# A change to a kernel

A Trainium2 kernel in Tile. Each change is traced through the code before it is run; then its result is given, and at the end why.

## The inputs

From the reference program:

~~~python
D_MODEL = 1024
BATCH = 1
SEQ = 1024
DEPTH = 1
DEC_BATCH = 8
DEC_SEQ = 16
PAST_LEN = 1024
CHUNK = 64
Q_BLOCK = 128
N_HEADS = 4
HEAD_DIM = 64
V_DIM = 2 * HEAD_DIM
ATTN_WIDTH = N_HEADS * V_DIM
CONV_WIDTH = D_MODEL - ATTN_WIDTH
MIX_WIDTH = ATTN_WIDTH + CONV_WIDTH
CONV_K = 31
QK_COLS = N_HEADS * 2 * HEAD_DIM
IN_COLS = 2 * QK_COLS + ATTN_WIDTH + 2 * CONV_WIDTH
D_FF = 4 * D_MODEL
N_MEM = 256
MEM_HEADS = 4
MEM_HEAD_DIM = 128
MEM_WIDTH = MEM_HEADS * MEM_HEAD_DIM
N_BUCKETS = 32
MAX_DISTANCE = 128
EPS = 1e-6
NEG_INF = -1e30
kernel_name = 'hybrid_diffattn_conformer_stream_step'
_drawn_inputs = setup_inputs
def setup_inputs(seed: int = 0) -> dict:
    key = jax.random.key(seed)
    ks = jax.random.split(key, 40)
    def nrm(k, shape, scale):
        return jax.random.normal(k, shape, jnp.float32) * scale
    def gain(k, shape):
        return 1.0 + 0.05 * jax.random.normal(k, shape, jnp.float32)
    return {
        'x_prompt': nrm(ks[0], (BATCH, SEQ, D_MODEL), 1.0),
        'x_sample': nrm(ks[1], (DEC_BATCH, DEC_SEQ, D_MODEL), 1.0),
        'cache_k': nrm(ks[2], (DEPTH, DEC_BATCH, PAST_LEN, N_HEADS, 2, HEAD_DIM), 1.0),
        'cache_v': nrm(ks[3], (DEPTH, DEC_BATCH, PAST_LEN, N_HEADS, V_DIM), 1.0),
        'cache_conv': nrm(ks[4], (DEPTH, DEC_BATCH, CONV_K - 1, CONV_WIDTH), 0.5),
        'cache_mem_k': nrm(ks[5], (DEPTH, DEC_BATCH, N_MEM, MEM_HEADS, MEM_HEAD_DIM), 1.0),
        'cache_mem_v': nrm(ks[6], (DEPTH, DEC_BATCH, N_MEM, MEM_HEADS, MEM_HEAD_DIM), 1.0),
        'mem_prompt': nrm(ks[7], (BATCH, N_MEM, D_MODEL), 1.0),
        'rel_table': nrm(ks[8], (N_BUCKETS, N_HEADS), 0.5),
        'g_mix': gain(ks[9], (DEPTH, D_MODEL)),
        'w_in': nrm(ks[10], (DEPTH, D_MODEL, IN_COLS), D_MODEL ** -0.5),
        'g_q': gain(ks[11], (DEPTH, HEAD_DIM)),
        'g_k': gain(ks[12], (DEPTH, HEAD_DIM)),
        'lam_vec': nrm(ks[13], (DEPTH, 4, HEAD_DIM), 0.1),
        'g_sub': gain(ks[14], (DEPTH, V_DIM)),
        'w_conv': nrm(ks[15], (DEPTH, CONV_K, CONV_WIDTH), CONV_K ** -0.5),
        'b_conv': nrm(ks[16], (DEPTH, CONV_WIDTH), 0.02),
        'ln_g': gain(ks[17], (DEPTH, CONV_WIDTH)),
        'ln_b': nrm(ks[18], (DEPTH, CONV_WIDTH), 0.02),
        'w_out': nrm(ks[19], (DEPTH, MIX_WIDTH, D_MODEL), MIX_WIDTH ** -0.5),
        'g_cross': gain(ks[20], (DEPTH, D_MODEL)),
        'g_mem': gain(ks[21], (DEPTH, D_MODEL)),
        'w_mq': nrm(ks[22], (DEPTH, D_MODEL, MEM_WIDTH), D_MODEL ** -0.5),
        'w_mk': nrm(ks[23], (DEPTH, D_MODEL, MEM_WIDTH), D_MODEL ** -0.5),
        'w_mv': nrm(ks[24], (DEPTH, D_MODEL, MEM_WIDTH), D_MODEL ** -0.5),
        'g_mq': gain(ks[25], (DEPTH, MEM_HEAD_DIM)),
        'g_mk': gain(ks[26], (DEPTH, MEM_HEAD_DIM)),
        'w_mo': nrm(ks[27], (DEPTH, MEM_WIDTH, D_MODEL), MEM_WIDTH ** -0.5),
        'g_ffn': gain(ks[28], (DEPTH, D_MODEL)),
        'w_ff1': nrm(ks[29], (DEPTH, D_MODEL, D_FF), D_MODEL ** -0.5),
        'w_ff2': nrm(ks[30], (DEPTH, D_FF, D_MODEL), D_FF ** -0.5),
    }
def setup_inputs(seed=0):
    import zlib
    import numpy as np
    out = dict(_drawn_inputs(seed))
    spreads = {}
    factors = {'lam_vec': 7.027, 'b_conv': 3.875, 'ln_b': 7.834, 'g_cross': 8.0, 'g_mq': 8.0}
    for name, (base, spread) in spreads.items():
        noise = np.random.default_rng([zlib.crc32(name.encode()), seed]).standard_normal(out[name].shape)
        drawn = base * np.exp(spread * noise) if base else spread * noise
        out[name] = __import__('jax').numpy.asarray(drawn.astype(out[name].dtype))
    for name, factor in factors.items():
        out[name] = (out[name] * factor).astype(out[name].dtype)
    return out
~~~

## The kernel

This version passes the check below. Parts that the changes do not touch are left out, as marked.

~~~python
# ... lines 1 to 5 stand in the diff
from concourse.masks import make_identity
from concourse._compat import with_exitstack
F32 = mybir.dt.float32
R32 = mybir.dt.float32r
AF = mybir.ActivationFunctionType
ALU = mybir.AluOpType
AX = mybir.AxisListType
PSUM = bass.MemoryType.PSUM
DRAM = bass.MemoryType.DRAM
P = 128
D = 1024
KT = D // P
NT = 9
NH = 4
EPS = 1e-6
# ... lines 21 to 23 left out
    (-255, -91, 15), (-90, -64, 14), (-63, -46, 13), (-45, -32, 12), (-31, -23, 11),
    (-22, -16, 10), (-15, -12, 9), (-11, -8, 8), (-7, -7, 7), (-6, -6, 6), (-5, -5, 5),
    (-4, -4, 4), (-3, -3, 3), (-2, -2, 2), (-1, -1, 1), (0, 0, 0), (1, 1, 17), (2, 2, 18),
    (3, 3, 19), (4, 4, 20), (5, 5, 21), (6, 6, 22), (7, 7, 23), (8, 11, 24), (12, 15, 25),
    (16, 22, 26), (23, 31, 27), (32, 45, 28), (46, 63, 29), (64, 90, 30), (91, 127, 31),
# ... lines 29 to 36 stand in the diff
def kernel_body(
    ctx: ExitStack, tc: tile.TileContext,
    x_prompt, x_sample, cache_k, cache_v, cache_conv, cache_mem_k, cache_mem_v, mem_prompt,
    rel_table, g_mix, w_in, g_q, g_k, lam_vec, g_sub, w_conv, b_conv, ln_g, ln_b, w_out,
    g_cross, g_mem, w_mq, w_mk, w_mv, g_mq, g_mk, w_mo, g_ffn, w_ff1, w_ff2,
    y_prompt, y_sample, k_prompt, v_prompt, conv_prompt, mem_k_prompt, mem_v_prompt,
    k_sample, v_sample, conv_sample,
):
    nc = tc.nc
    act, dve, pool, pe, sp = nc.scalar, nc.vector, nc.gpsimd, nc.tensor, nc.sync
    xf = [x_prompt[0, t * P:(t + 1) * P, :] for t in range(8)]
    xf.append(x_sample.rearrange("b t d -> (b t) d"))
    yf = [y_prompt[0, t * P:(t + 1) * P, :] for t in range(8)]
    yf.append(y_sample.rearrange("b t d -> (b t) d"))
    kf = [k_prompt[0, 0, t * P:(t + 1) * P].rearrange("t h m d -> t h (m d)") for t in range(8)]
    kf.append(k_sample[0].rearrange("b t h m d -> (b t) h (m d)"))
    vf = [v_prompt[0, 0, t * P:(t + 1) * P] for t in range(8)]
    vf.append(v_sample[0].rearrange("b t h e -> (b t) h e"))
    cst = ctx.enter_context(tc.tile_pool(name="cst", bufs=1))
    dram = ctx.enter_context(tc.tile_pool(name="dram", bufs=1, space=DRAM))
    wpool = ctx.enter_context(tc.tile_pool(name="wpool", bufs=WB))
    rpool = ctx.enter_context(tc.tile_pool(name="rpool", bufs=RB))
    small = ctx.enter_context(tc.tile_pool(name="small", bufs=4))
    def sm(w, tag, bufs=None):
# ... lines 61 to 68 stand in the diff
        raw = rpool.tile([P, 512], F32, name=name + "r", tag="r")
        for dst, src in dst_srcs:
            sp.dma_start(dst(raw), src)
        act.copy(u[:, 0, :n], raw[:, :n])
        nsplit[0] += 1
# ... lines 74 to 81 stand in the diff
        pe.matmul(out, ll, rh, start=False, stop=last)
    def split(dst_h, dst_l, ps, scale=None):
        if scale is None:
            act.copy(dst_h, ps)
            dve.tensor_sub(dst_l, ps, f32(dst_h))
        else:
            act.activation(dst_h, ps, AF.Copy, scale=scale)
            dve.scalar_tensor_tensor(out=dst_l, in0=ps, scalar=scale, in1=f32(dst_h),
# ... lines 90 to 95 stand in the diff
    ident = cst.tile([P, P], F32, name="ident")
    make_identity(nc, ident)
    neghalf = cst.tile([P, 8], F32, name="neghalf")
# ... lines 99 to 112 stand in the diff
    def load_x(t):
        xt = wk.tile([P, D], F32, name=f"x_{t}", tag="big", bufs=3)
        sp.dma_start(xt, xf[t])
        return xt
    xs = [load_x(t) for t in range(3)]
    NROW = 48
    NC_ = {}
    rows = wk.tile([P, 512], F32, name="rows", tag="zn", bufs=4)[:NROW, :P]
    r0 = 0
    for nm, src, n in (("g_mix", g_mix, 8), ("g_cross", g_cross, 8), ("g_mem", g_mem, 8),
                       ("g_ffn", g_ffn, 8), ("b_conv", b_conv, 4), ("ln_g", ln_g, 4),
                       ("ln_b", ln_b, 4), ("g_sub", g_sub, 1), ("g_mq", g_mq, 1)):
        sp.dma_start(rows[r0:r0 + n, :], src[0].rearrange("(k p) -> k p", p=P))
        NC_[nm] = r0
        r0 += n
    for nm, src in (("g_q", g_q), ("g_k", g_k)):
        NC_[nm] = r0
        for j in range(2):
            sp.dma_start(rows[r0:r0 + 1, j * 64:(j + 1) * 64], src)
        r0 += 1
    cols = cst.tile([P, NROW], F32, name="cols")
# ... lines 134 to 136 left out
    def col(nm, k=0):
        j = NC_[nm] + k
        return cols[:, j:j + 1]
    hT = [[None, None] for _ in range(3)]
    def norm_transpose(g):
        for j in range(3):
            t = 3 * g + j
            xt = xs[t]
            scr = rpool.tile([P, 512], F32, name=f"xs_{t}", tag="r")
            ms2 = sm(2, "msx2")
            for q in range(2):
                act.activation(scr, xt[:, q * 512:(q + 1) * 512], AF.Square, scale=1.0 / 32, accum_out=ms2[:, q:q + 1])
            ms = sm(1, "ms")
            pool.tensor_scalar(ms, ms2[:, 0:1], ms2[:, 1:2], EPS, op0=ALU.add, op1=ALU.add)
            rs = sm(1, "rs")
            rpow(rs, ms, 1)
            dve.tensor_scalar_mul(xt, xt, rs)
        for half in range(2):
            hT[g][half] = hp_.tile([P, 2, 4, 384], R32, name=f"h{g}_{half}", tag="hT")
            for kk in range(4):
                k = half * 4 + kk
                ps = bank("xT")
                for j in range(3):
                    pe.transpose(ps[:, j * P:(j + 1) * P], xs[3 * g + j][:, k * P:(k + 1) * P], ident)
# ... lines 161 to 228 stand in the diff
    for c in range(4):
# ... lines 230 to 236 stand in the diff
    dve.tensor_scalar_mul(gq, col("g_q"), -0.125)
    gqk = cst.tile([P, 1], F32, name="gqk")
    dve.tensor_mul(gqk, gq, col("g_k"))
    gmkb = cst.tile([P, P], F32, name="gmkb")
    sp.dma_start(gmkb, g_mk[0].partition_broadcast(P))
    lamb = wk.tile([P, 512], F32, name="lamb", tag="zn", bufs=4)[:, :256].rearrange("p (a d) -> p a d", a=4)
    sp.dma_start(lamb.rearrange("p a d -> p (a d)"),
                 lam_vec[0].rearrange("a d -> (a d)").partition_broadcast(P))
    lamp = wk.tile([P, 512], F32, name="lamp", tag="zn", bufs=4)[:, :128].rearrange("p (a d) -> p a d", a=2)
    dve.tensor_mul(lamp, lamb[:, 0::2, :], lamb[:, 1::2, :])
# ... lines 247 to 252 stand in the diff
    tabT = wk.tile([P, 512], F32, name="tabT", tag="zn", bufs=4)[:NH, :32]
    sp.dma_start(tabT, rel_table.rearrange("b h -> h b"))
    diag = wk.tile([P, 512], F32, name="diag", tag="zn", bufs=4)[:NH, :NDIAG]
    for lo, hi, b in BUCKETS:
        pool.tensor_copy(diag[:, lo + 255:hi + 256],
                         tabT[:, b:b + 1].broadcast_to([NH, hi - lo + 1]))
    dve.tensor_scalar(diag, diag, tabT[:, FAR:FAR + 1], -1.0, op0=ALU.subtract, op1=ALU.mult)
    ddiag = dram.tile([NH, NDIAG], F32, name="ddiag")
    sp.dma_start(ddiag, diag)
    brev = wk.tile([P, NH, 256], F32, name="brev", tag="big", bufs=3)
# ... lines 263 to 265 left out
    flip = wk.tile([P, 512], F32, name="flip", tag="zn", bufs=4)[:, :P]
# ... lines 267 to 269 left out
    bias = wk.tile([P, NH, 256], F32, name="bias", tag="big", bufs=3)
    dbias = dram.tile([16, NH, 256], F32, name="dbias")
# ... lines 272 to 282 left out
    selo = cst.tile([P, NH, 16], F32, name="selo")
# ... lines 284 to 295 left out
    mrow = wk.tile([P, 512], F32, name="mrow", tag="zn", bufs=4)[:, :64].rearrange("p (h q) -> p h q", h=NH)
    pool.memset(mrow, 0.0)
    pool.affine_select(out=mrow, in_=mrow, pattern=[[-32, NH], [-1, 16]], compare_op=ALU.not_equal, fill=1.0,
                       base=0, channel_multiplier=1)
    m0 = sm(1, "m0", 1)
# ... lines 301 to 378 stand in the diff
                dve.bn_aggr(out=mv, in_=st)
                ve = sm(1, "ve")
                pool.tensor_scalar_add(ve, mv[:, 1:2], EPS)
                rs = sm(1, "vrs")
                rpow(rs, ve, 1)
                x_ = wl.tile([P, 512], F32, name=f"xn{t}", tag="xn", bufs=3)
                dve.tensor_scalar(x_, ps, mv[:, 0:1], rs, op0=ALU.subtract, op1=ALU.mult)
                xn.append(x_)
                yield
            for ct in range(4):
                ps = bk("kT", f"cvT{g}_{ct}")
# ... lines 390 to 397 stand in the diff
                yield
    biasm, kSs, vss, qrs = {}, {}, {}, {}
    def load_bias(h):
        b = wk.tile([P, 512], F32, name=f"biasm{h}", tag="biasm", bufs=1)
        pool.memset(b[:, 0:256], 0.0)
        sp.dma_start(b[:, 256:512], dbm[:, h, :])
        biasm[h] = b
    def load_half(wi, h, c):
        r = wk.tile([P, 4, 2, 2, 64], F32, name=f"r{wi}_{h}_{c}", tag="rq", bufs=2)
        sp.dma_start(r.rearrange("p t m b d -> p t (m b d)"),
                     dq[wi][c * 512:(c + 1) * 512, h * 256:(h + 1) * 256].rearrange("(t p) c -> p t c", p=P))
        return r
    def prep_keys(h, kS, c):
        kr = load_half(1, h, c)
        for tp in range(2):
            ps = bk("tr", f"kst{h}_{c}_{tp}")
# ... lines 414 to 417 left out
            kk = slice(c * 512 + tp * 256, c * 512 + tp * 256 + 256)
# ... lines 419 to 423 left out
        vr = wk.tile([P, 4, P], F32, name=f"vr{h}_{c}", tag="rv", bufs=4)
# ... lines 425 to 427 left out
        ps = bk("tr", f"qst{h}_{pr}")
# ... lines 429 to 435 left out
    def attend(h, i, qs, kS, s0):
# ... lines 437 to 440 left out
        for m in range(2):
            pm = wk.tile([P, 1024], F32, name=f"p{h}_{i}_{m}", tag=f"p{m}", bufs=2 - m)
            mn = 3e38
            for lo, hi in ((0, c0), (c0, nk)):
# ... lines 445 to 451 left out
                add = biasm[h][:, 512 - n:512] if hi == nk else zero.broadcast_to([P, n])
# ... lines 453 to 459 left out
        cc = sm(1, "cc")
# ... lines 461 to 473 left out
    def pair_values(h, pr, wT, vs, s0):
# ... lines 475 to 487 left out
        ms = sm(2, "ms2")
# ... lines 489 to 519 left out
    def prompt_rest(h, i, st):
        pr = i // 2
        if i % 2 == 0:
            st["wT"] = [wk.tile([P, 2, 4, P], F32, name=f"wT{h}_{pr}_{jb}", tag="wT", bufs=4) for jb in range((2 * pr + 1) // 4 + 1)]
# ... lines 524 to 526 left out
    def alternate(a, b):
        live = [a, b]
        while live:
            for it in list(live):
                try:
                    next(it)
                except StopIteration:
                    live.remove(it)
                    continue
                yield
    def prompt_stream():
        st = {}
        prev = None
        for h in range(NH):
            for i in range(8):
                new = prompt_tile(h, i, st)
                if prev is None:
                    yield from new
                else:
                    yield from alternate(new, prev)
                prev = prompt_rest(h, i, st)
        yield from prev
    sx = {}
    def sample_setup():
# ... lines 551 to 562 left out
        for dst, wi, gain in ((q8, 0, gq), (k8, 1, col("g_k"))):
# ... lines 564 to 570 left out
            act.activation(dst.rearrange("p h q -> p (h q)"), ps, AF.Copy, scale=gain)
        r = rpool.tile([P, NH, P], F32, name="n8_2", tag="r")
        sp.dma_start(r.rearrange("p h e -> p (h e)"), dv[8 * P:9 * P, :])
        act.copy(v8[:, 0], r)
        pool.tensor_sub(v8[:, 1], r, f32(v8[:, 0]))
        bd = []
        for j in range(2):
            z = ws.tile([P, 640], F32, name=f"bd{j}", bufs=1)
            pool.memset(z, 0.0)
            bd.append(z)
        sx.update(biass=biass, biasn=biasn, q8=q8, k8=k8, v8=v8, bd=bd)
    def sample_keys(b):
        q8, z = sx["q8"], sx["bd"][b % 2]
        for m in range(2):
            mr = slice(m * 64, m * 64 + 64)
            pool.tensor_copy(z[mr].rearrange("p (h c) -> p h c", c=160)[:, :, m * 16:m * 16 + 16],
                             q8[mr, :, b * 16:(b + 1) * 16])
        zh = [z[:, h * P:(h + 1) * P] for h in range(NH)]
# ... lines 589 to 602 stand in the diff
            init, mn[0] = mn[0], sm(1, "smn", bufs=8)
            add = biass if c else zero.broadcast_to([P, 512])
            dve.tensor_tensor_reduce(out=pm[:, c * 512:(c + 1) * 512], in0=sb, in1=add, scale=1.0, scalar=init,
                                     op0=ALU.add, op1=ALU.min, accum_out=mn[0])
        sx["z", b] = zh
        sx["sc", b] = (pm, mn[0])
    def sample_weights(b):
        biasn, k8 = sx["biasn"], sx["k8"]
        zh = sx["z", b]
        pm, m1 = sx["sc", b]
        sb = bk("acc", f"ss{b}_2")
# ... lines 614 to 617 left out
        dve.tensor_tensor_reduce(out=pm[:, 1024:1152], in0=sb[:, :P], in1=biasn[:, wb:wb + P], scale=1.0,
                                 scalar=m1, op0=ALU.add, op1=ALU.min, accum_out=mn)
        s = sm(1, "ssum")
        act.activation(pm, pm, AF.Exp, bias=mn, scale=-1.0, accum_out=s)
        yield
        r = sm(1, "sr1")
        dve.reciprocal(r, s)
        dve.tensor_mul(r, r, lamcol)
        cm = ws.tile([P, 64], F32, name=f"cm{b}", tag="cm")
        dve.tensor_scalar_mul(cm, selc, r)
        wt = ws.tile([P, 9, 2, 64], R32, name=f"wt{b}", tag="wt", bufs=1)
        for t0, n in ((0, 8), (8, 1)):
            ps = bk("acc", f"wt{b}_{n}")
            for t in range(n):
                pe.matmul(ps[:, t * 64:(t + 1) * 64], pm[:, (t0 + t) * P:(t0 + t + 1) * P], cm, start=True, stop=True)
            split(wt[:, t0:t0 + n, 0, :], wt[:, t0:t0 + n, 1, :], ps[:, :n * 64].rearrange("p (t q) -> p t q", q=64))
            yield
        sx["wt", b] = wt
    def sample_values(b):
        wt, v8 = sx["wt", b], sx["v8"]
        po = bk("acc", f"spo{b}")
# ... lines 639 to 645 stand in the diff
            pe.matmul(po, lw, vh, start=t == 0, stop=False)
            pe.matmul(po, lw, vl, start=False, stop=t == 8)
            if t < 8:
                yield
        raw = ws.tile([P, 512], F32, name=f"raw{b}", tag="half")
        act.copy(raw, po)
        ps = bk("acc", f"so{b}")
        for h in range(NH):
            pe.matmul(ps[:16, h * P:(h + 1) * P], selo[:, h, :], raw[:, h * P:(h + 1) * P], start=True, stop=True)
        o16 = ws.tile([P, 512], F32, name=f"o16_{b}", tag="half")[:16]
        act.copy(o16, ps[:16, :])
        sp.dma_start(mix[8 * P + b * 16:8 * P + (b + 1) * 16, :], o16)
        yield
    def sample_stream():
        sample_setup()
        yield
        yield from sample_keys(0)
        for b in range(8):
            yield from sample_weights(b)
            if b < 7:
                yield from alternate(sample_keys(b + 1), sample_values(b))
            else:
                yield from sample_values(b)
    dmk = dram.tile([256, 512], F32, name="dmk")
    dmv = dram.tile([256, 512], F32, name="dmv")
# ... lines 671 to 682 stand in the diff
                               accum_out=ms2[:, q:q + 1])
            ms = sm(1, "msm")
            pool.tensor_scalar(ms, ms2[:, 0:1], ms2[:, 1:2], EPS, op0=ALU.add, op1=ALU.add)
# ... lines 686 to 698 stand in the diff
                wu = []
                for kk in range(4):
                    src = wsrc[0, kk * 256:(kk + 1) * 256, n * 256:(n + 1) * 256].rearrange("(j p) c -> p j c", j=2)
                    wu.append(load_w([(lambda u: u.rearrange("p (j c) -> p j c", j=2), src)], 512, f"wm{which}{n}_{kk}"))
                    yield
                ps = bk("sc", f"m{which}{n}")
                for t in range(2):
                    for k in range(KT):
                        a = mh[:, k // 4]
                        c = (k % 2) * 256
                        mm3(ps[:, t * 256:(t + 1) * 256], a[:, 0, k % 4, t * P:(t + 1) * P], a[:, 1, k % 4, t * P:(t + 1) * P],
                            wu[k // 2][:, 0, c:c + 256], wu[k // 2][:, 1, c:c + 256], k == 0, k == KT - 1)
                yield
                mo = mhalf(f"m{which}o{n}")
                if which == "k":
                    sq = mhalf(f"mksq{n}")
                    act.activation(sq, ps, AF.Square, scale=1.0 / math.sqrt(P))
                    ms = sm(4, "mms4")
# ... lines 717 to 721 left out
                    rs = sm(4, "mrs4")
                    rpow(rs, ms, 4)
                    for c in range(4):
                        dve.scalar_tensor_tensor(out=mo[:, c * P:(c + 1) * P], in0=ps[:, c * P:(c + 1) * P],
                                                 scalar=rs[:, c:c + 1], in1=gmkb, op0=ALU.mult, op1=ALU.mult)
                else:
                    for t in range(2):
                        act.activation(mo[:, t * 256:(t + 1) * 256], ps[:, t * 256:(t + 1) * 256], AF.Copy, scale=vm[t][1])
# ... lines 730 to 732 left out
                dst = dmk if which == "k" else dmv
                sp.dma_start(dst.rearrange("(t p) c -> p t c", p=P)[:, :, n * 256:(n + 1) * 256], mv_)
                yield
    def weave(*streams):
        live = [[it, n, a, z, 0] for it, n, a, z in streams]
        while live:
            e = min(live, key=lambda e: e[2] + (e[3] - e[2]) * e[4] / e[1])
            e[4] += 1
            try:
                next(e[0])
# ... lines 743 to 753 stand in the diff
    xpool = ctx.enter_context(tc.tile_pool(name="xpool", bufs=9, reuse_waits="tile"))
    pc = ExitStack()
    wk = pc.enter_context(tc.tile_pool(name="wkC", bufs=2, reuse_waits="tile"))
    pps = pc.enter_context(tc.tile_pool(name="ppsC", bufs=1, space=PSUM, reuse_waits="tile"))
    PB.update({"mm": 2, "tr": 2, "sc": 2, "kT": 1, "sx": 1})
    GO = (2, 0, 1)
    def new_group(nm, g, half):
        return (mt if half else hc).tile([P, 2, 4, 384], R32, name=f"{nm}{g}_{half}", tag="hT")
    mkT = wk.tile([P, 2, NH, 256], R32, name="mkT", bufs=1)
    mvs = wk.tile([P, 2, 512], F32, name="mvs", bufs=1)
    def half(name):
        return wk.tile([P, 512], F32, name=name, tag="half", bufs=4)
    def memory_operands():
        for t in range(2):
            mk = half(f"mk{t}")
            sp.dma_start(mk, dmk[t * P:(t + 1) * P, :])
            pt = bk("tr", f"mkt{t}")
# ... lines 771 to 783 left out
    def mixed_attention(g):
        om = []
        for t in range(3 * g, 3 * g + 3):
# ... lines 787 to 789 left out
            if t == 8:
                sq8 = half("sq8")
                act.activation(sq8, o_, AF.Square, scale=1.0 / math.sqrt(P))
                ms = sm(4, "ms4")
                dve.tensor_reduce(out=ms, in_=sq8.rearrange("p (h e) -> p h e", h=NH), axis=AX.X, op=ALU.add)
                pool.tensor_scalar_add(ms, ms, EPS)
                rs = sm(4, "rs4")
# ... lines 797 to 810 left out
        ps = bk("mm", f"pj{t}_{n}")
# ... lines 812 to 815 left out
        for hf in range(2):
# ... lines 817 to 843 left out
    for g in GO:
        for t in range(3 * g, 3 * g + 3):
            proj_add(mT, wo, KT, t, 1)
            ms2 = square_sum(t, half(f"x2s{t}"))
            ms = sm(1, "ms")
# ... lines 849 to 854 left out
    wq = [load_w_plain(w_mq[0, k * P:(k + 1) * P, :], 512, f"wq{k}") for k in range(KT)]
    QS = 128 ** -0.5
    def cross_q(g):
        sc_ = sm(12, "scl", bufs=3)
        raws = []
        for j in range(3):
# ... lines 861 to 864 left out
            sq = half(f"q2s{t}")
            act.activation(sq, ps, AF.Square, scale=1.0 / math.sqrt(P))
            ms = sm(4, "ms4")
            dve.tensor_reduce(out=ms, in_=sq.rearrange("p (h d) -> p h d", h=NH), axis=AX.X, op=ALU.add)
            pool.tensor_scalar(ms, ms, eps2[t], None, op0=ALU.add)
            rs = sm(4, "rs4")
# ... lines 871 to 886 left out
    def cross_scores(g, h, st):
        nj = 3 if g < 2 else 2
        pm = wk.tile([P, 3, 256], F32, name=f"cp{g}_{h}", tag="cp")
        s = sm(3, "cs3")
        for j0_ in range(0, nj, 2):
            j1 = min(j0_ + 2, nj)
            sc = bk("sc", f"cs{g}_{h}_{j0_}").rearrange("p (j k) -> p j k", j=2)
# ... lines 894 to 901 left out
            for j in range(j0_, j1):
                act.activation(pm[:, j, :], sc[:, j - j0_, :], AF.Exp, bias=nb[:, j - j0_:j - j0_ + 1],
                               scale=scl[g][:, 3 * h + j:3 * h + j + 1], accum_out=s[:, j:j + 1])
# ... lines 905 to 909 left out
        st[g, h] = pm
    def cross_values(g, h, st):
# ... lines 912 to 915 left out
        for kt in range(2):
# ... lines 917 to 919 left out
            pT.append(wpool.tile([P, 512], F32, name=f"cpT{g}_{h}_{kt}", tag="w"))
# ... lines 921 to 929 left out
    def cross_prompt_stream():
        st = {}
        prev = iter(())
        for g in GO:
            for h in range(NH):
                yield from alternate(cross_scores(g, h, st), prev)
                prev = cross_values(g, h, st)
        yield from prev
    cx = {}
    def mem_scores(b):
# ... lines 940 to 943 left out
        kr = wpool.tile([P, 2, 512], F32, name=f"mkr{b}", tag="w")
        sp.dma_start(kr, cache_mem_k[0, b].rearrange("(t p) h d -> p t (h d)", p=P))
        sc = bk("sx", f"msc{b}")
        for hp in range(2):
# ... lines 948 to 986 left out
        ps = bk("sx", f"mso{b}")
# ... lines 988 to 997 left out
        ps = bk("sx", "o2sT")
# ... lines 999 to 1008 left out
    for g in (0, 1, 2):
        for t in range(3 * g, 3 * g + 3):
# ... lines 1011 to 1013 left out
            ms = sm(1, "ms")
# ... lines 1015 to 1019 left out
    wk = ctx.enter_context(tc.tile_pool(name="wkF", bufs=2, reuse_waits="tile"))
    pin["p"] = ctx.enter_context(tc.tile_pool(name="ppsF", bufs=8, space=PSUM, reuse_waits="tile"))
    GS = [2] * 16
    j0 = 0
    for gi, G in enumerate(GS):
        hid = {}
        for j in range(j0, j0 + G):
            w1 = []
            for half in range(2):
                src = w_ff1[0, half * 512:(half + 1) * 512, j * P:(j + 1) * P].rearrange("(k p) c -> p k c", p=P)
# ... lines 1030 to 1065 left out
def kernel(**inputs):
# ... lines 1067 to 1073 left out
    for name in _INS:
        a = _np.ascontiguousarray(inputs[name])
        arrays[f"in_{name}_dram"] = a
        args.append(nc.dram_tensor(f"in_{name}_dram", a.shape, _mybir.dt.from_np(a.dtype), kind="ExternalInput").ap())
    for i, (shape, dtype) in enumerate(_OUTS):
        dt = _mybir.dt.from_np(_np.dtype(dtype))
        args.append(nc.dram_tensor(f"out_{i}_dram", shape, dt, kind="ExternalOutput").ap())
# ... lines 1081 to 1084 left out
~~~

## The check

Each version is built for the chip and then run in the instruction-level simulator with its race detector on. The run must end, and the outputs must be finite and agree with the reference within bounds. A version can fail by a data race, a semaphore race, a deadlock, NaN or inf, wrong values, a read of memory that it has not written, or a refusal by the build. The simulator fills memory that was never written with NaN and refuses most reads of bytes that still belong to an earlier tile. Tile gives a tile its slot at its first write; tiles of one tag take their slots in the order in which the code first writes them, while other ready work may be reordered; a deadlock over slots is found when the kernel is built.

## Change 1, to the kernel above

~~~diff
--- before.py
+++ after.py
@@ -1,5 +1,6 @@
 import math
 from contextlib import ExitStack
+from itertools import islice
 import concourse.bass as bass
 import concourse.tile as tile
 from concourse import mybir
@@ -29,8 +30,10 @@
 ]
 FAR = 15
 NDIAG = 383
-WB, RB = 9, 6
-WP, WL, WS, WM = (0, .95), (.05, .25), (.05, 1), (.6, 1)
+WB, RB, VB, KB = 8, 6, 3, 3
+NS1 = 100
+W1S, W1G = (0, 1), (0, 1)
+WP, WL, WS, WM = (0, .95), (.2, .8), (0, 1), (.4, .95)
 def f32(ap):
     return ap.bitcast(F32)
 @with_exitstack
@@ -61,8 +64,10 @@
         return small.tile([P, w], F32, name=tag, tag=tag, bufs=bufs)
     wx = []
     nsplit, every = [0], [3]
-    def load_w(dst_srcs, n, name):
-        if wx and nsplit[0] % 11 >= 9:
+    def load_w(dst_srcs, n, name, ring=None):
+        if ring:
+            u = ring[0].tile([P, 2, 512], R32, name=name, tag=ring[1], bufs=ring[2])
+        elif wx and nsplit[0] % 11 >= 9:
             u = wx[0].tile([P, 2, 512], R32, name=name, tag="wx")
         else:
             u = wpool.tile([P, 2, 512], R32, name=name, tag="w")
@@ -74,8 +79,8 @@
         eng = pool if nsplit[0] % every[0] else dve
         eng.tensor_sub(u[:, 1, :n], raw[:, :n], f32(u[:, 0, :n]))
         return u
-    def load_w_plain(src, n, name):
-        return load_w([(lambda u: u[:, :n], src)], n, name)
+    def load_w_plain(src, n, name, ring=None):
+        return load_w([(lambda u: u[:, :n], src)], n, name, ring)
     def mm3(out, lh, ll, rh, rl, first, last):
         pe.matmul(out, lh, rh, start=first, stop=False)
         pe.matmul(out, lh, rl, start=False, stop=False)
@@ -90,6 +95,10 @@
                                      op0=ALU.mult, op1=ALU.subtract)
     def rpow(out, ms, n):
         pool.tensor_tensor(out, ms, neghalf[:, :n], op=ALU.pow)
+    def gate(out, x, scale, bias):
+        act.activation(out, x, AF.Exp, scale=scale, bias=bias)
+        pool.tensor_scalar_add(out, out, 1.0)
+        dve.reciprocal(out, out)
     def tok(a, k, t, hl):
         g, c = divmod(t, 3)
         return a[g][k // 4][:, hl, k % 4, c * P:(c + 1) * P]
@@ -99,14 +108,12 @@
     pool.memset(neghalf, -0.5)
     zero = cst.tile([P, 1], F32, name="zero")
     pool.memset(zero, 0.0)
-    p1 = ExitStack()
-    hp_ = p1.enter_context(tc.tile_pool(name="hp", bufs=6, reuse_waits="tile"))
+    pg, p1 = ExitStack(), ExitStack()
+    hp_ = pg.enter_context(tc.tile_pool(name="hp", bufs=6, reuse_waits="tile"))
+    wg = pg.enter_context(tc.tile_pool(name="wkg", bufs=2, reuse_waits="tile"))
     wk = p1.enter_context(tc.tile_pool(name="wk1", bufs=2, reuse_waits="tile"))
     wx.append(p1.enter_context(tc.tile_pool(name="wx", bufs=2, reuse_waits="tile")))
     pps = p1.enter_context(tc.tile_pool(name="pps1", bufs=8, space=PSUM, reuse_waits="tile"))
-    pca, pcv = ExitStack(), ExitStack()
-    cva = pca.enter_context(tc.tile_pool(name="cva", bufs=1, side="right", reuse_waits="tile"))
-    cv = pcv.enter_context(tc.tile_pool(name="cv", bufs=4, side="right", reuse_waits="tile"))
     pin = {"p": pps}
     def bank(name):
         return pin["p"].tile([P, 512], F32, name=name, tag="ps")
@@ -161,68 +168,46 @@
                 split(hT[g][half][:, 0, kk, :], hT[g][half][:, 1, kk, :], ps[:, :384], col("g_mix", k))
         for t in range(3 * g + 3, min(3 * g + 6, NT)):
             xs.append(load_x(t))
-    def load_wz(ct):
-        wz = []
-        for kk in range(4):
-            dst = []
-            for j in range(2):
-                k = 2 * kk + j
-                src = w_in[0, k * P:(k + 1) * P, 1536:2560].rearrange("p (s c) -> p s c", s=2)[:, :, ct * P:(ct + 1) * P]
-                dst.append((lambda u, j=j: u[:, j * 256:(j + 1) * 256].rearrange("p (s c) -> p s c", s=2), src))
-            wz.append(load_w(dst, 512, f"wz{ct}_{kk}"))
-        return wz
-    acc = cva.tile([P, 4, 1152], F32, name="acc", tag="acc")
-    cpb, csb = [], []
-    for ct in range(4):
-        cp = cv.tile([P, 1054], F32, name=f"cp{ct}", tag="cp")
-        cs = cv.tile([P, 8, 46], F32, name=f"cs{ct}", tag="cs")
-        cpb.append(cp)
-        csb.append(cs)
-        pool.memset(cp[:, 0:30], 0.0)
-    def glu(ct, wz, g):
-        cp, cs = cpb[ct], csb[ct]
-        pab = [bank(f"zu{ct}_{g}_{s}") for s in range(2)]
-        for s in range(2):
-            for k in range(KT):
-                o = (k % 2) * 256 + s * P
-                mm3(pab[s][:, :384], wz[k // 2][:, 0, o:o + P], wz[k // 2][:, 1, o:o + P],
-                    hT[g][k // 4][:, 0, k % 4, :], hT[g][k // 4][:, 1, k % 4, :], k == 0, k == KT - 1)
-        sg = wk.tile([P, 384], F32, name=f"sg{ct}_{g}", tag="sg")
-        act.activation(sg, pab[1][:, :384], AF.Sigmoid)
-        n = 384 if g < 2 else 256
-        dve.tensor_mul(cp[:, 30 + g * 384:30 + g * 384 + n], pab[0][:, :n], sg[:, :n])
-        if g == 2:
-            dve.tensor_mul(cs[:, :, 30:46], pab[0][:, 256:384].rearrange("p (b t) -> p b t", t=16),
-                           sg[:, 256:384].rearrange("p (b t) -> p b t", t=16))
-    def history(ct):
-        hist = cv.tile([120, 2, P], F32, name=f"hist{ct}", tag="hist", bufs=1)
-        for j in range(2):
-            sp.dma_start(hist[:, j, :], cache_conv[0, 4 * j:4 * j + 4, :, ct * P:(ct + 1) * P].rearrange("b t c -> (b t) c"))
-        ps = bank(f"hi{ct}")
-        for j in range(2):
-            pe.transpose(ps[:, j * 120:(j + 1) * 120], hist[:, j, :], ident[:120, :120])
-        dve.tensor_copy(csb[ct][:, :, 0:30], ps[:, :240].rearrange("p (b t) -> p b t", t=30))
-    def conv_state(ct):
-        cp, cs = cpb[ct], csb[ct]
-        ps = bank(f"st{ct}")
-        pe.transpose(ps[:30, 0:P], cp[:, 1024:1054], ident)
-        for j in range(2):
-            cst_ = cv.tile([P, 4, 30], F32, name=f"cst{ct}_{j}", tag="cst", bufs=2)
-            pool.tensor_copy(cst_, cs[:, 4 * j:4 * j + 4, 16:46])
-            pe.transpose(ps[:120, (1 + j) * P:(2 + j) * P], cst_.rearrange("p b t -> p (b t)"), ident)
-        convp = cv.tile([30, P], F32, name=f"convp{ct}", tag="convp", bufs=1)
-        convs = cv.tile([120, 2, P], F32, name=f"convs{ct}", tag="convs", bufs=1)
-        act.copy(convp, ps[:30, 0:P])
-        act.copy(convs, ps[:120, P:3 * P].rearrange("p (j c) -> p j c", j=2))
-        sp.dma_start(conv_prompt[0, 0, :, ct * P:(ct + 1) * P], convp)
-        for j in range(2):
-            sp.dma_start(conv_sample[0, 4 * j:4 * j + 4, :, ct * P:(ct + 1) * P].rearrange("b t c -> (b t) c"), convs[:, j, :])
-    wz0 = None
+    gkb = cst.tile([P, 64], F32, name="gkb")
+    sp.dma_start(gkb, g_k[0].partition_broadcast(P))
+    dq = [dram.tile([NT * P, D], F32, name="dq0"), dram.tile([NT * P, D], F32, name="dq1")]
+    dv = dram.tile([NT * P, 512], F32, name="dv")
+    def project(wi, wu, t):
+        ps = bank(f"z{wi}_{t}")
+        for k in range(KT):
+            mm3(ps, tok(hT, k, t, 0), tok(hT, k, t, 1), wu[k][:, 0, :], wu[k][:, 1, :], k == 0, k == KT - 1)
+        zn = wk.tile([P, 512], F32, name=f"zn{wi}_{t}", tag="zn", bufs=4)
+        if wi == 2:
+            act.copy(zn, ps)
+            sp.dma_start(vf[t].rearrange("t h e -> t (h e)"), zn)
+            sp.dma_start(dv[t * P:(t + 1) * P, :], zn)
+            return
+        sq = wk.tile([P, 512], F32, name=f"sq{wi}_{t}", tag="sq")
+        act.activation(sq, ps, AF.Square, scale=0.125)
+        ms = sm(8, "ms8")
+        dve.tensor_reduce(out=ms, in_=sq.rearrange("p (a d) -> p a d", a=8), axis=AX.X, op=ALU.add)
+        pool.tensor_scalar_add(ms, ms, EPS)
+        rs = sm(8, "rs8")
+        rpow(rs, ms, 8)
+        dve.tensor_mul(zn.rearrange("p (a d) -> p a d", a=8), ps.rearrange("p (a d) -> p a d", a=8),
+                       rs.unsqueeze(2).broadcast_to([P, 8, 64]))
+        zd = wk.tile([P, 8, 2, 64], F32, name=f"zd{wi}_{t}", tag="big", bufs=3)
+        act.copy(zd, zn.rearrange("p (a d) -> p a d", a=8).unsqueeze(2).broadcast_to([P, 8, 2, 64]))
+        sp.dma_start(dq[wi][t * P:(t + 1) * P, :], zd.rearrange("p a b d -> p (a b d)"))
+        if wi == 1:
+            ko = wk.tile([P, 512], F32, name=f"ko{t}", tag="sq")
+            pool.tensor_mul(ko.rearrange("p (a d) -> p a d", a=8), zn.rearrange("p (a d) -> p a d", a=8),
+                            gkb.unsqueeze(1).broadcast_to([P, 8, 64]))
+            sp.dma_start(kf[t].rearrange("t h c -> t (h c)"), ko)
+    def load_qkv(wi):
+        return [load_w_plain(w_in[0, k * P:(k + 1) * P, wi * 512:(wi + 1) * 512], 512, f"wqkv{wi}_{k}") for k in range(KT)]
+    wq = None
     for g in range(3):
         norm_transpose(g)
         if g == 0:
-            wz0 = load_wz(0)
-        glu(0, wz0, g)
+            wq = load_qkv(0)
+        for t in range(3 * g, 3 * g + 3):
+            project(0, wq, t)
     wcrow = wk.tile([P, 512], F32, name="wcrow", tag="zn", bufs=4)[:31]
     sp.dma_start(wcrow, w_conv[0])
     ps0 = bank("ps0")
@@ -230,7 +215,6 @@
         pe.transpose(ps0[:, c * 32:c * 32 + 31], wcrow[:, c * P:(c + 1) * P], ident[:31, :31])
     wc = cst.tile([P, 4, 31], F32, name="wc")
     dve.tensor_copy(wc, ps0[:, :128].rearrange("p (c j) -> p c j", j=32)[:, :, :31])
-    history(0)
     gsub = cst.tile([P, 1], F32, name="gsub")
     dve.tensor_scalar_mul(gsub, col("g_sub"), 1.0 - LAM_INIT)
     gq = cst.tile([P, 1], F32, name="gq")
@@ -247,6 +231,8 @@
     lams = sm(2, "lams", 1)
     dve.tensor_reduce(out=lams, in_=lamp, axis=AX.X, op=ALU.add)
     act.activation(lams, lams, AF.Exp)
+    nln = cst.tile([P, 8], F32, name="nln")
+    dve.tensor_scalar_mul(nln, cols[:, NC_["ln_g"]:NC_["ln_g"] + 8], -1.0)
     neglam = cst.tile([P, 1], F32, name="neglam")
     dve.tensor_sub(neglam, lams[:, 1:2], lams[:, 0:1])
     dve.tensor_scalar_add(neglam, neglam, -LAM_INIT)
@@ -301,78 +287,119 @@
     dve.tensor_reduce(out=m0, in_=mrow, axis=AX.XY, op=ALU.add)
     dve.tensor_scalar(lamcol, m0, -1.0, -1.0, op0=ALU.add, op1=ALU.mult)
     dve.scalar_tensor_tensor(out=lamcol, in0=lamcol, scalar=neglam, in1=m0, op0=ALU.mult, op1=ALU.add)
-    for ct in range(1, 4):
-        wz = load_wz(ct)
-        history(ct)
-        for g in range(3):
-            glu(ct, wz, g)
-            if g == 0:
-                conv_state(ct - 1)
-    conv_state(3)
-    gkb = cst.tile([P, 64], F32, name="gkb")
-    sp.dma_start(gkb, g_k[0].partition_broadcast(P))
-    dq = [dram.tile([NT * P, D], F32, name="dq0"), dram.tile([NT * P, D], F32, name="dq1")]
-    dv = dram.tile([NT * P, 512], F32, name="dv")
-    for wi in range(3):
-        wu = [load_w_plain(w_in[0, k * P:(k + 1) * P, wi * 512:(wi + 1) * 512], 512, f"wqkv{wi}_{k}") for k in range(KT)]
+    for wi in (1, 2):
+        wu = load_qkv(wi)
         for t in range(NT):
-            ps = bank(f"z{wi}_{t}")
-            for k in range(KT):
-                mm3(ps, tok(hT, k, t, 0), tok(hT, k, t, 1), wu[k][:, 0, :], wu[k][:, 1, :], k == 0, k == KT - 1)
-            zn = wk.tile([P, 512], F32, name=f"zn{wi}_{t}", tag="zn", bufs=4)
-            if wi == 2:
-                act.copy(zn, ps)
-                sp.dma_start(vf[t].rearrange("t h e -> t (h e)"), zn)
-                sp.dma_start(dv[t * P:(t + 1) * P, :], zn)
-                continue
-            sq = wk.tile([P, 512], F32, name=f"sq{wi}_{t}", tag="sq")
-            act.activation(sq, ps, AF.Square, scale=0.125)
-            ms = sm(8, "ms8")
-            dve.tensor_reduce(out=ms, in_=sq.rearrange("p (a d) -> p a d", a=8), axis=AX.X, op=ALU.add)
-            pool.tensor_scalar_add(ms, ms, EPS)
-            rs = sm(8, "rs8")
-            rpow(rs, ms, 8)
-            dve.tensor_mul(zn.rearrange("p (a d) -> p a d", a=8), ps.rearrange("p (a d) -> p a d", a=8),
-                           rs.unsqueeze(2).broadcast_to([P, 8, 64]))
-            zd = wk.tile([P, 8, 2, 64], F32, name=f"zd{wi}_{t}", tag="big", bufs=3)
-            act.copy(zd, zn.rearrange("p (a d) -> p a d", a=8).unsqueeze(2).broadcast_to([P, 8, 2, 64]))
-            sp.dma_start(dq[wi][t * P:(t + 1) * P, :], zd.rearrange("p a b d -> p (a b d)"))
-            if wi == 1:
-                ko = wk.tile([P, 512], F32, name=f"ko{t}", tag="sq")
-                pool.tensor_mul(ko.rearrange("p (a d) -> p a d", a=8), zn.rearrange("p (a d) -> p a d", a=8),
-                                gkb.unsqueeze(1).broadcast_to([P, 8, 64]))
-                sp.dma_start(kf[t].rearrange("t h c -> t (h c)"), ko)
-    for pair in ((0, 1), (2, 3)):
-        for j in range(31):
-            for c in pair:
-                ap_, as_ = acc[:, c, 0:1024], acc[:, c, 1024:1152].rearrange("p (b t) -> p b t", t=16)
-                wj = wc[:, c, j:j + 1]
-                if j == 0:
-                    dve.tensor_scalar(ap_, cpb[c][:, 0:1024], wj, col("b_conv", c), op0=ALU.mult, op1=ALU.add)
-                    dve.tensor_scalar(as_, csb[c][:, :, 0:16], wj, col("b_conv", c), op0=ALU.mult, op1=ALU.add)
-                else:
-                    dve.scalar_tensor_tensor(out=ap_, in0=cpb[c][:, j:j + 1024], scalar=wj, in1=ap_,
-                                             op0=ALU.mult, op1=ALU.add)
-                    dve.scalar_tensor_tensor(out=as_, in0=csb[c][:, :, j:j + 16], scalar=wj, in1=as_,
-                                              op0=ALU.mult, op1=ALU.add)
+            project(wi, wu, t)
     p1.close()
     wx.clear()
-    pcv.close()
     p2 = ExitStack()
     pps = p2.enter_context(tc.tile_pool(name="pps2", bufs=1, space=PSUM, reuse_waits="tile"))
-    wk = p2.enter_context(tc.tile_pool(name="wkA", bufs=2, reuse_waits="tile"))
+    ws = p2.enter_context(tc.tile_pool(name="wkS", bufs=2, side="right", reuse_waits="tile"))
+    pcv = ExitStack()
+    cv = pcv.enter_context(tc.tile_pool(name="cv", bufs=2, side="right", reuse_waits="tile"))
     mix = dram.tile([NT * P, 512], F32, name="mix")
     dcv = dram.tile([3, P, 4, 384], F32, name="dcv")
+    dacc = dram.tile([4, P, 1152], F32, name="dacc")
     PB = {"sc": 2, "tr": 1, "kT": 2, "ss": 2, "acc": 1}
     def bk(tag, name):
         return pps.tile([P, 512], F32, name=name, tag=tag, bufs=PB[tag])
+    def load_wz(ct):
+        wz = []
+        for kk in range(4):
+            dst = []
+            for j in range(2):
+                k = 2 * kk + j
+                src = w_in[0, k * P:(k + 1) * P, 1536:2560].rearrange("p (s c) -> p s c", s=2)[:, :, ct * P:(ct + 1) * P]
+                dst.append((lambda u, j=j: u[:, j * 256:(j + 1) * 256].rearrange("p (s c) -> p s c", s=2), src))
+            wz.append(load_w(dst, 512, f"wz{ct}_{kk}"))
+        return wz
+    def history(ct, cs):
+        hist = cv.tile([120, 2, P], F32, name=f"hist{ct}", tag="hist", bufs=1)
+        for j in range(2):
+            sp.dma_start(hist[:, j, :], cache_conv[0, 4 * j:4 * j + 4, :, ct * P:(ct + 1) * P].rearrange("b t c -> (b t) c"))
+        ps = bk("tr", f"hi{ct}")
+        for j in range(2):
+            pe.transpose(ps[:, j * 120:(j + 1) * 120], hist[:, j, :], ident[:120, :120])
+        dve.tensor_copy(cs[:, :, 0:30], ps[:, :240].rearrange("p (b t) -> p b t", t=30))
+    def conv_state(ct, cp, cs):
+        ps = bk("tr", f"st{ct}")
+        pe.transpose(ps[:30, 0:P], cp[:, 1024:1054], ident)
+        for j in range(2):
+            cst_ = cv.tile([P, 4, 30], F32, name=f"cst{ct}_{j}", tag="cst", bufs=2)
+            pool.tensor_copy(cst_, cs[:, 4 * j:4 * j + 4, 16:46])
+            pe.transpose(ps[:120, (1 + j) * P:(2 + j) * P], cst_.rearrange("p b t -> p (b t)"), ident)
+        convp = cv.tile([30, P], F32, name=f"convp{ct}", tag="convp", bufs=1)
+        convs = cv.tile([120, 2, P], F32, name=f"convs{ct}", tag="convs", bufs=1)
+        act.copy(convp, ps[:30, 0:P])
+        act.copy(convs, ps[:120, P:3 * P].rearrange("p (j c) -> p j c", j=2))
+        sp.dma_start(conv_prompt[0, 0, :, ct * P:(ct + 1) * P], convp)
+        for j in range(2):
+            sp.dma_start(conv_sample[0, 4 * j:4 * j + 4, :, ct * P:(ct + 1) * P].rearrange("b t c -> (b t) c"), convs[:, j, :])
+    def gated(ct, g, cp, cs, wz):
+        pab = {}
+        for s in (1, 0):
+            pab[s] = bk("sc", f"zu{ct}_{g}_{s}")
+            for k in range(KT):
+                o = (k % 2) * 256 + s * P
+                mm3(pab[s][:, :384], wz[k // 2][:, 0, o:o + P], wz[k // 2][:, 1, o:o + P],
+                    hT[g][k // 4][:, 0, k % 4, :], hT[g][k // 4][:, 1, k % 4, :], k == 0, k == KT - 1)
+                if k % 4 == 3:
+                    yield
+            if s:
+                sg = wg.tile([P, 384], F32, name=f"sg{ct}_{g}", tag="sg", bufs=1)
+                gate(sg, pab[1][:, :384], -1.0, 0.0)
+        n = 384 if g < 2 else 256
+        dve.tensor_mul(cp[:, 30 + g * 384:30 + g * 384 + n], pab[0][:, :n], sg[:, :n])
+        if g == 2:
+            dve.tensor_mul(cs[:, :, 30:46], pab[0][:, 256:384].rearrange("p (b t) -> p b t", t=16),
+                           sg[:, 256:384].rearrange("p (b t) -> p b t", t=16))
+        yield
+    def conv_taps(ct, cp, cs):
+        acc = cv.tile([P, 1152], F32, name=f"acc{ct}", tag="acc", bufs=1)
+        ap_, as_ = acc[:, 0:1024], acc[:, 1024:1152]
+        av = as_.rearrange("p (b t) -> p b t", t=16)
+        for j in range(31):
+            wj = wc[:, ct, j:j + 1]
+            if j == 0:
+                dve.tensor_scalar(ap_, cp[:, 0:1024], wj, col("b_conv", ct), op0=ALU.mult, op1=ALU.add)
+                pool.tensor_scalar(av, cs[:, :, 0:16], wj, col("b_conv", ct), op0=ALU.mult, op1=ALU.add)
+            else:
+                dve.scalar_tensor_tensor(out=ap_, in0=cp[:, j:j + 1024], scalar=wj, in1=ap_, op0=ALU.mult, op1=ALU.add)
+                tp = cv.tile([P, 8, 16], F32, name=f"tp{ct}_{j}", tag="tp", bufs=2)
+                pool.tensor_scalar(tp, cs[:, :, j:j + 16], wj, None, op0=ALU.mult)
+                pool.tensor_add(av, tp, av)
+            if j % 2:
+                yield
+        sp.dma_start(dacc[ct], acc)
+        yield
+    def conv_stream():
+        wz, taps, prev = load_wz(0), iter(()), None
+        for ct in range(4):
+            cp = cv.tile([P, 1054], F32, name=f"cp{ct}", tag="cp")
+            cs = cv.tile([P, 8, 46], F32, name=f"cs{ct}", tag="cs")
+            pool.memset(cp[:, 0:30], 0.0)
+            history(ct, cs)
+            for g in range(3):
+                yield from alternate(gated(ct, g, cp, cs, wz), islice(taps, 5))
+                if g == 0 and prev:
+                    conv_state(ct - 1, *prev)
+            if ct < 3:
+                wz = load_wz(ct + 1)
+            yield from taps
+            prev = (cp, cs)
+            taps = conv_taps(ct, cp, cs)
+        conv_state(3, *prev)
+        yield from taps
     def conv_norm():
         for g in range(3):
             xn = []
             for t in range(3 * g, 3 * g + 3):
                 ps = bk("ss", f"cvt{t}")
+                al = wl.tile([P, 4, P], F32, name=f"al{t}", tag="al", bufs=1)
+                sp.dma_start(al, dacc[:, :, t * P:(t + 1) * P].rearrange("c p t -> p c t"))
                 for ct in range(4):
-                    pe.transpose(ps[:, ct * P:(ct + 1) * P], acc[:, ct, t * P:(t + 1) * P], ident)
+                    pe.transpose(ps[:, ct * P:(ct + 1) * P], al[:, ct, :], ident)
                 st = sm(6, "bst")
                 dve.bn_stats(out=st, in_=ps)
                 mv = sm(2, "bmv")
@@ -390,8 +417,8 @@
                 for j in range(3):
                     pe.transpose(ps[:, j * P:(j + 1) * P], xn[j][:, ct * P:(ct + 1) * P], ident)
                 sg = wl.tile([P, 384], F32, name=f"sl{g}_{ct}", tag="sl", bufs=1)
-                act.activation(sg, ps[:, :384], AF.Sigmoid, scale=col("ln_g", ct), bias=col("ln_b", ct))
-                zt = wl.tile([P, 384], F32, name=f"zt{g}_{ct}", tag="zt", bufs=2)
+                gate(sg, ps[:, :384], nln[:, ct:ct + 1], nln[:, 4 + ct:5 + ct])
+                zt = wl.tile([P, 384], F32, name=f"zt{g}_{ct}", tag="zt", bufs=1)
                 dve.tensor_scalar(zt, ps[:, :384], col("ln_g", ct), col("ln_b", ct), op0=ALU.mult, op1=ALU.add)
                 pool.tensor_mul(zt, zt, sg)
                 sp.dma_start(dcv[g, :, ct], zt)
@@ -589,14 +616,16 @@
         pm = ws.tile([P, 1152], F32, name=f"sp{b}", tag="sp", bufs=2)
         biass, mn = sx["biass"], [3e38]
         for c in range(2):
-            kr = ws.tile([P, 4, 512], F32, name=f"kr{b}_{c}", tag="kr")
-            sp.dma_start(kr, cache_k[0, b, c * 512:(c + 1) * 512].rearrange("(t p) h m d -> p t (h m d)", p=P))
+            kr = []
+            for cc in range(2):
+                kr.append(ws.tile([P, 2, 512], F32, name=f"kr{b}_{c}_{cc}", tag="kr", bufs=KB))
+                sp.dma_start(kr[cc], cache_k[0, b, c * 512 + cc * 256:c * 512 + cc * 256 + 256].rearrange("(t p) h m d -> p t (h m d)", p=P))
             sb = bk("ss", f"ss{b}_{c}")
             for h in range(NH):
                 ps = bk("kT", f"kT{b}_{c}_{h}")
                 for t in range(4):
-                    pe.transpose(ps[:, t * P:(t + 1) * P], kr[:, t, h * P:(h + 1) * P], ident)
-                u = ws.tile([P, 512], F32, name=f"ku{b}_{c}_{h}", tag="ku", bufs=3)
+                    pe.transpose(ps[:, t * P:(t + 1) * P], kr[t // 2][:, t % 2, h * P:(h + 1) * P], ident)
+                u = ws.tile([P, 512], F32, name=f"ku{b}_{c}_{h}", tag="ku", bufs=2)
                 (act.copy if h % 2 else dve.tensor_copy)(u, ps)
                 pe.matmul(sb, zh[h], u, start=h == 0, stop=h == NH - 1)
                 yield
@@ -639,7 +668,7 @@
         for t in range(9):
             lw = wt[:, t].rearrange("p l q -> p (l q)")
             if t < 8:
-                u = load_w_plain(cache_v[0, b, t * P:(t + 1) * P].rearrange("p h e -> p (h e)"), 512, f"vu{b}_{t}")
+                u = load_w_plain(cache_v[0, b, t * P:(t + 1) * P].rearrange("p h e -> p (h e)"), 512, f"vu{b}_{t}", (ws, "vu", VB))
                 vh, vl = u[:, 0, :], u[:, 1, :]
             else:
                 vh, vl = (v8[:, hl].rearrange("p h e -> p (h e)") for hl in range(2))
@@ -671,12 +700,18 @@
     def mhalf(name):
         return ws.tile([P, 512], F32, name=name, tag="half")
     def memory_stream():
-        mm_ = []
         vm = []
-        mem2 = ws.tile([P, 2, D], F32, name="mem2", tag="kr")
+        mh = wl.tile([P, 2, 2, 4, 256], R32, name="mem", bufs=1)
         for t in range(2):
-            xt = mem2[:, t, :]
+            xt = ws.tile([P, D], F32, name=f"mem{t}", tag="kr", bufs=KB)
             sp.dma_start(xt, mem_prompt[0, t * P:(t + 1) * P, :])
+            for hf in range(2):
+                ps = bk("kT", f"memT{t}_{hf}")
+                for kk in range(4):
+                    pe.transpose(ps[:, kk * P:(kk + 1) * P], xt[:, (4 * hf + kk) * P:(4 * hf + kk + 1) * P], ident)
+                for kk in range(4):
+                    split(mh[:, hf, 0, kk, t * P:(t + 1) * P], mh[:, hf, 1, kk, t * P:(t + 1) * P],
+                          ps[:, kk * P:(kk + 1) * P], col("g_mem", 4 * hf + kk))
             ms2 = sm(2, "msm2")
             for q in range(2):
                 act.activation(mhalf(f"mems{t}_{q}"), xt[:, q * 512:(q + 1) * 512], AF.Square, scale=1.0 / 32,
@@ -686,13 +721,6 @@
             rs = sm(1, "rsm")
             rpow(rs, ms, 1)
             vm.append((ms, rs))
-            mm_.append(xt)
-        mh = cva.tile([P, 2, 2, 4, 256], R32, name="mem", tag="acc")
-        for k in range(KT):
-            ps = bk("kT", f"memT{k}")
-            for t in range(2):
-                pe.transpose(ps[:, t * P:(t + 1) * P], mm_[t][:, k * P:(k + 1) * P], ident)
-            split(mh[:, k // 4, 0, k % 4, :], mh[:, k // 4, 1, k % 4, :], ps[:, :256], col("g_mem", k))
             yield
         for which, wsrc in (("k", w_mk), ("v", w_mv)):
             for n in range(2):
@@ -743,11 +771,14 @@
             except StopIteration:
                 live.remove(e)
     every[0] = 1000
+    samples = sample_stream()
+    weave((islice(samples, NS1), NS1, *W1S), (conv_stream(), 122, *W1G))
+    pcv.close()
+    pg.close()
+    wk = p2.enter_context(tc.tile_pool(name="wkA", bufs=2, reuse_waits="tile"))
     wl = p2.enter_context(tc.tile_pool(name="wkL", bufs=2, side="right", reuse_waits="tile"))
-    ws = p2.enter_context(tc.tile_pool(name="wkS", bufs=2, side="right", reuse_waits="tile"))
-    weave((prompt_stream(), 176, *WP), (conv_norm(), 21, *WL), (sample_stream(), 161, *WS), (memory_stream(), 32, *WM))
+    weave((prompt_stream(), 176, *WP), (conv_norm(), 21, *WL), (samples, 161 - NS1, *WS), (memory_stream(), 26, *WM))
     p2.close()
-    pca.close()
     every[0] = 2
     mt = ctx.enter_context(tc.tile_pool(name="mt", bufs=3, reuse_waits="tile"))
     hc = ctx.enter_context(tc.tile_pool(name="hc", bufs=3, reuse_waits="tile"))
~~~

### Trace

1. Hunks in order.
- Import `islice`; `WB` 9→8, new `VB`, `KB`, `NS1`, weights.
- `load_w` gets `ring`, so its tile can come from a named pool.
- `gate` replaces Sigmoid by Exp, add one, reciprocal.
- Pools: `hp_` and new `wg` go into `pg`; `cva` is gone.
- GLU leaves phase 1. `project(0, ...)` moves into the `g` loop beside `norm_transpose`; `gkb`, `dq`, `dv` move up.
- `nln` = minus eight columns of `cols`.
- wi 1 and 2 loop over `project`. Phase 2 opens `ws`, then `cv`, on the right; `conv_stream` computes GLU and taps and stores `dacc`.
- `conv_norm` reads `dacc` through `al`; `zt` drops to one buffer.
- `kr` becomes two half tiles in 3 slots; `ku` has 2; values use `vu`.
- `memory_stream` transposes per token tile, with `mh` in `wl`.
- Two weaves, with `pcv.close()` and `pg.close()` between them.

2. Does sharing "big" between `x_t` and `zd` lock the slots (three, 4096 B each)? x_0..x_2 hold all three. `norm_transpose(0)` ends with `xs.append(load_x(t))` for 3, 4, 5, which refill them once x_0..x_2 are released. Then `project(0, wq, 0)` first writes `zd0_0`, also "big", and no slot is free until x_3 is released by readers that stand later in the code. This is a true inversion, so every tag those later readers need has to be examined.

3. For g=1, Square needs x_3 (loaded), a tile of "r", and "msx2", "ms", "rs", none of which `zd` holds. "r" was last taken by eight wq raws, each released by its copy and subtraction. The wq tiles need eight "w" slots: nsplit is 0..7, so `nsplit[0] % 11 >= 9` never holds, and `WB` is exactly 8. "hT" has six slots for six tiles. Banks: z0_0..z0_2 come before xT; each is freed by Square and by the multiply into zn. zn0..zn2 fit in four slots and "sq" is freed by the reduce. So g=1 transposes do not depend on `zd`. As other ready work may pass a blocked write, x_3..x_5 are released, zd0..zd2 take their slots and drain by DMA, and then x_6..x_8 load.

4. Middle trip, g=1 projecting 3, 4, 5: zn3 takes the fourth slot; zn4 and zn5 need zn0 and zn1, which are freed by the copies into zd0 and zd1, themselves now possible. zd3 waits for x_6, whose readers are g=2. The g=2 xT banks follow z0_3..z0_5, and those are freed once zn3..zn5 are written. Three of four zn slots are held. Last trip: g=2 loads no more x, and zd6..zd8 follow zd3..zd5. No cycle, under the stated reordering rule.

5. Does `gate` compute sigmoid with legal operands? `act.activation(out, x, AF.Exp, ...)` reads PSUM into SBUF; `pool.tensor_scalar_add(out, out, 1.0)` touches only SBUF, as the Trainium skill's PSUM page requires of GpSimd; `dve.reciprocal` is in SBUF. With scale -1 the result is 1/(1+exp(-x)). In the norm, `nln` spans NC_["ln_g"] to +8, covering ln_g (4) and ln_b (4), adjacent in the table, so -g·x-b is right. Arguments are of order one, so no overflow is expected. `cols` is filled before `nln`.

6. Do the generators cover all taps? `gated` yields 2+2+1 = 5 times. `conv_taps` yields at j=1,3,..,29, that is 15, plus one after the DMA. Three `islice(taps, 5)` take 15; `yield from taps` then runs j=30 and the store. `islice` stops without consuming an extra item. The multiply stands after the whole loop over s, so `sg` exists before it; in g=2, n is 256 and columns 256:384 go to `cs[:, :, 30:46]`.

7. Is `cp` overwritten while taps still read it? At ct=1, cp1 takes the second slot while taps0 read cp0. `conv_state(0, *prev)` comes after g=0. taps0 are issued whole before cp2 is written, so cp2 waits on readers already issued. At the end, `conv_state(3, *prev)` and taps3 read cp3. All bytes exist: columns 0:30 by memset, 30:1054 by 384+384+256; cs 0:30 by `history`, 30:46 by g=2. `acc` is single: acc1 waits only for the store of acc0. Pool writes columns 1024:1152 and DVE 0:1024, and both are written at j=0 before accumulation. `tp` and `av` are SBUF operands on Pool; Tile inserts the waits between its cores.

8. wz slots: old four plus new four make eight "w" tiles, and the sample's values go to "vu". A `vu` tile lives within one step, so three slots suffice. The conv stream takes PSUM "sc" and "tr"; the sample's long-held tiles are in "ss" and "acc". `pab[1]` is read by `gate` before the next "sc" need. 2+1+2+2+1 = 8 banks.

9. `dacc[ct]` is [P,1152]; `dacc[:, :, t*P:(t+1)*P]` as p c t fills [P,4,P], t=8 reading 1024:1152. The store is issued before the load and the DRAM tile is tracked, so the wait the DMA page demands is generated. The transposed values match the old `acc[:, ct, ...]`.

10. `kr[t // 2][:, t % 2, ...]`: c=1, t=3 reads kr[1] block 1, rows 896..1023, as before. Two of three slots are held across yields; the memory tile uses one, within one step. `mh[:, hf, 0, kk, t*P:...]` equals the old k//4, k%4 layout, and one kT bank holds four transposes.

11. Pool nesting. Left: `hp`, `wkg`, then `wk1`, `wx`; p1 closes first. `pg` closes after conv_stream, the last reader of hT. Right: ws, cv; cv closes before wl opens. `islice(samples, NS1)` leaves the rest of `samples` for the second weave, and `ws` and `pps` stay open. Could `sample_setup` now touch the closed `wk` or the unset `wl`? Lines 551-562 are left out; the printed tiles use `ws` or `rpool`.

12. Space. First weave, visible large terms in bytes: wpool 32768, rpool 12288, hT 73728, sg 1536. ws: bd 5120, sp 9216, kr 12288, ku 4096, cm 512, wt 4608, vu 12288, half 4096. cv: cp 8448, cs 2944, hist 1024, cst 960, convp 512, convs 1024, acc 4608, tp 1024. Sum 193088 against roughly 212992. Constants, `small` and the hidden setup tiles plausibly add 15 to 19 KB, so this may be tight, and the total cannot be formed. Second weave against the old one: -18432 +16384 +2048 -1536 -4096 -4096 -2048 +12288 = +512, plus 32 for `nln`. The growth is small.

13. Weighing. No printed line leads to a race, a wrong index or an unwritten read. The remaining doubts are room during the first weave and the "big" inversion. The riskiest new access is the first write of `zd0_0`; it is closed by `norm_transpose(1)`, whose readers of x_3..x_5 need nothing held by `zd`. The forecast is a pass, with a build refusal for space next and a slot deadlock after it.

Verdict before the run: it passes the check (chance of passing: 75 in 100).

### Result

The version passed the check.

## Why change 1 passed

A near version deadlocked:

~~~text
DeadlockException: Deadlock detected!
Tile vr2_0_5247 (needed by I-5248, InstDMACopy from kernel.py::452) is waiting for a slot of tag 'rv' of pool 'wkA' (bufs=4); all of that tag's slots are held by vr0_0_3953, vr0_1_4161, vr1_0_4527, vr1_1_4828.
Tile biasm2_5172 (needed by I-5173, InstMemset from kernel.py::429) is waiting for a slot of tag 'biasm' of pool 'wkA' (bufs=1); all of that tag's slots are held by biasm1_4460.
Tile mem1_5018 (needed by I-5019, InstDMACopy from kernel.py::707) is waiting for a slot of tag 'kr' of pool 'wkS' (bufs=3); all of that tag's slots are held by kr6_1_0_4776, kr6_1_1_4778, mem0_5007.
[cut]
~~~

From that version to this one:

~~~diff
--- before.py
+++ after.py
@@ -701,9 +701,16 @@
         return ws.tile([P, 512], F32, name=name, tag="half")
     def memory_stream():
-        mm_ = []
         vm = []
+        mh = wl.tile([P, 2, 2, 4, 256], R32, name="mem", bufs=1)
         for t in range(2):
             xt = ws.tile([P, D], F32, name=f"mem{t}", tag="kr", bufs=KB)
             sp.dma_start(xt, mem_prompt[0, t * P:(t + 1) * P, :])
+            for hf in range(2):
+                ps = bk("kT", f"memT{t}_{hf}")
+                for kk in range(4):
+                    pe.transpose(ps[:, kk * P:(kk + 1) * P], xt[:, (4 * hf + kk) * P:(4 * hf + kk + 1) * P], ident)
+                for kk in range(4):
+                    split(mh[:, hf, 0, kk, t * P:(t + 1) * P], mh[:, hf, 1, kk, t * P:(t + 1) * P],
+                          ps[:, kk * P:(kk + 1) * P], col("g_mem", 4 * hf + kk))
             ms2 = sm(2, "msm2")
             for q in range(2):
@@ -715,11 +722,4 @@
             rpow(rs, ms, 1)
             vm.append((ms, rs))
-            mm_.append(xt)
-        mh = wl.tile([P, 2, 2, 4, 256], R32, name="mem", bufs=1)
-        for k in range(KT):
-            ps = bk("kT", f"memT{k}")
-            for t in range(2):
-                pe.transpose(ps[:, t * P:(t + 1) * P], mm_[t][:, k * P:(k + 1) * P], ident)
-            split(mh[:, k // 4, 0, k % 4, :], mh[:, k // 4, 1, k % 4, :], ps[:, :256], col("g_mem", k))
             yield
         for which, wsrc in (("k", w_mk), ("v", w_mv)):
@@ -778,5 +778,5 @@
     wk = p2.enter_context(tc.tile_pool(name="wkA", bufs=2, reuse_waits="tile"))
     wl = p2.enter_context(tc.tile_pool(name="wkL", bufs=2, side="right", reuse_waits="tile"))
-    weave((prompt_stream(), 176, *WP), (conv_norm(), 21, *WL), (samples, 161 - NS1, *WS), (memory_stream(), 32, *WM))
+    weave((prompt_stream(), 176, *WP), (conv_norm(), 21, *WL), (samples, 161 - NS1, *WS), (memory_stream(), 26, *WM))
     p2.close()
     every[0] = 2
~~~

Memory stream and sample stream share tag "kr" with `KB` = 3 and tag "kT" with 2 banks. `sample_keys` holds two "kr" tiles across its yields, so memory can count on only one.

In this version, `xt = ws.tile([P, D], F32, name=f"mem{t}", tag="kr", bufs=KB)` is followed, before the `yield`, by every reader of that tile: eight transposes in two `memT{t}_{hf}` banks and two Square activations. mem0 can therefore drain without waiting for mem1, and then give its slot to mem1. Only `mh` and the scalars in `vm` outlive the step.

The near version collected both tiles in `mm_` and transposed both in the later `k` loop. Its message shows the result: mem1 waits while "kr" is held by kr6_1_0, kr6_1_1 and mem0. mem0 could not leave, since its eight transposes go to eight `memT{k}` banks, each of which also needs mem1's transpose before it can be released, and "kT" has 2 banks. The likely closing of the ring is tag "kT": the memT banks need mem1, and the remaining kT6_1 transposes that would free the two kr tiles queue behind those banks. The message is cut and names no kT wait, nor how the "rv" and "biasm" waits join.

The deciding rule is given under "The check": a slot goes at first write, in code order within a tag. The message names only the waiting tiles and the holders. The build stops, so nothing reaches a chip.

The trace in hindsight. The forecast was right. Step 10 decided it: "Two of three slots are held across yields; the memory tile uses one, within one step." That is the difference that matters from the near version (the weave count 32 to 26 only follows the number of yields), though the step did not follow the kT banks. The byte sums recount to 193088 and +512, and the yields to 5 and 16. Step 11 rested on left-out lines for `sample_setup`, and step 12 on a guess of 15 to 19 KB for hidden tiles. The pass shows that the left-out lines do no harm and that the tiles fit, without confirming the guessed size; it also settles the "big" order of x and zd raised in steps 2 to 4. Step 13 ranked zd0_0 as riskiest; the deadlock seen nearby was over "kr".

To carry over. When one stream borrows a slot ring from another that holds all but one slot across its yields, check that each borrowed tile's last reader is written before the next borrowed tile's first write, and follow the PSUM tag both streams share.
